# A change to a kernel

A Trainium2 kernel in Tile. Each change is traced through the code before it is run; then its result is given, and at the end why.

## The inputs

From the reference program:

~~~python
D_MODEL = 1024
BATCH = 1
SEQ = 256
DEPTH = 1
HEAD_DIM = 64
N_HEADS_A = D_MODEL // (2 * HEAD_DIM)
N_HEADS_B = D_MODEL // (2 * HEAD_DIM)
WIDTH_A = N_HEADS_A * HEAD_DIM
WIDTH_B = N_HEADS_B * HEAD_DIM
MIX_WIDTH = WIDTH_A + WIDTH_B
N_IDX_HEADS = 8
IDX_DIM = 64
TOPK_MAX = 256
D_FF = 2816
N_BUCKETS = 32
MAX_DISTANCE = 128
SPARSE_BLOCK = 32
SB_BLOCK = 128
N_SUBLAYERS = 3
N_MOD = 3 * N_SUBLAYERS
EPS = 1e-6
IN_SIZES = [WIDTH_A, WIDTH_A, WIDTH_A, N_IDX_HEADS * IDX_DIM, IDX_DIM, N_IDX_HEADS,
            WIDTH_B, WIDTH_B, WIDTH_B]
IN_COLS = sum(IN_SIZES)
IN_SPLITS = list(np.cumsum(IN_SIZES)[:-1])
DEPTH_2 = 2
N_A = DEPTH_2 // 2
N_B = DEPTH_2 - N_A
DIFF_HEADS = 8
DIFF_HEAD_DIM = 64
DIFF_V_DIM = 2 * DIFF_HEAD_DIM
DIFF_QK_WIDTH = DIFF_HEADS * 2 * DIFF_HEAD_DIM
DIFF_V_WIDTH = DIFF_HEADS * DIFF_V_DIM
MLA_HEADS = 8
MLA_NOPE = 128
MLA_ROPE = 64
MLA_V = 128
Q_LORA = 384
KV_LORA = 256
D_FF_2 = 4 * D_MODEL
ROPE_THETA = 10000.0
SUBLN_EPS = 1e-5
def setup_inputs(seed=0):
    out = dict(first_inputs(seed))
    for name, value in second_inputs(seed + 1).items():
        if name != "x":
            out[name + "_2"] = value
    return out
def setup_inputs(seed=0):
    import zlib
    import numpy as np
    out = dict(_drawn_inputs(seed))
    spreads = {}
    factors = {'g_out_b': 3.159,
     'attn_norm_g_2': 3.169,
     'lambda_q2_2': 8.0,
     'lambda_k2_2': 6.884,
     'subln_g_2': 4.569,
     'kv_in_norm_g_2': 8.0,
     'kv_norm_g_2': 8.0,
     'q_norm_g_2': 8.0,
     'mlp_norm_g_2': 2.743,
     'final_norm_g_2': 7.879,
     'lambda_q1_2': 6.194,
     'lambda_k1_2': 3.055}
    for name, (base, spread) in spreads.items():
        noise = np.random.default_rng([zlib.crc32(name.encode()), seed]).standard_normal(out[name].shape)
        drawn = base * np.exp(spread * noise) if base else spread * noise
        out[name] = __import__('jax').numpy.asarray(drawn.astype(out[name].dtype))
    for name, factor in factors.items():
        out[name] = (out[name] * factor).astype(out[name].dtype)
    return out
~~~

## The kernel

This version passes the check below. Parts that the changes do not touch are left out, as marked.

~~~python
import math
from contextlib import ExitStack
import numpy as np
import concourse.bass as bass
import concourse.tile as tile
from concourse import mybir
from concourse._compat import with_exitstack
F32 = mybir.dt.float32
F32R = mybir.dt.float32r
BF16 = mybir.dt.bfloat16
AF = mybir.ActivationFunctionType
ALU = mybir.AluOpType
PSUM = bass.MemoryType.PSUM
DRAM = bass.MemoryType.DRAM
P = 128
S = 256
D = 1024
KD = D // P
# ... lines 19 to 23 left out
EPS = 1e-6
SUBLN_EPS = 1e-5
LAMBDA_INIT = 0.8 - 0.6 * math.exp(-0.0)
WI_SCALE = 512.0 ** -0.5
MLA_SCALE = 192.0 ** -0.5
BIASW = 384
NR = 7
NW = 10
AHEAD = NR - 2
RAWC = 1024
GRP = 6
GRPO = 4
# ... lines 36 to 44 stand in the diff
ASP = 1
MPE = 0
MG = 1
NF = 5
NRAW = 4
M0 = 7
SPARE = (3, 3)
MSP = (2, 0)
MLE = 1
TQ = 1
C_C = 0
C_GPRE = 8
# ... lines 57 to 73 left out
def ffn_seq(M, start, grp, lead=0):
    ops, d = [], 0
    for m in range(start, M):
        ops.append(("up", m))
        for _ in range(0 if m < lead - 1 else 2 if m > start or not start else 0):
            if d < min(m, M - grp):
                ops.append(("dn", d))
                d += 1
    while d < M - grp:
# ... lines 83 to 85 left out
def plan():
# ... lines 87 to 121 left out
    for i, p in enumerate(mix):
        out.append(p)
        due += 0.0 if i < MIXA[0] or MIXA[1] <= i < MIXA[2] else RATE[1] if i < MIXA[1] else RATE[2]
# ... lines 125 to 161 left out
def pack_stream(a):
# ... lines 163 to 167 left out
    o_qa, o_ka, o_va, o_qi, o_ki, _, o_qb, o_kb, o_vb = offs[:9]
    def ktiles(w):
        return w.reshape(w.shape[0] // P, P, w.shape[1]).transpose(1, 0, 2)
    def piece(key):
        n = key[0]
        if n == "ad0":
            _, k, q = key
            w = a["w_ada"][0][512 * q:512 * q + 512]
            w = np.concatenate([w[:, P * k:P * k + P], w[:, D + P * k:D + P * k + P]], axis=1)
        elif n == "s0":
            _, k, q = key
            w = a["w_ffn_up" if q else "w_ffn_gate"][0, 0][P * k:P * k + P, :M0 * P]
        elif n == "f2":
            r = slice(256 * key[1], 256 * key[1] + 256)
            w = np.concatenate([a["w_ffn_gate"][0, 1][r, 0:256], a["w_ffn_up"][0, 1][r, 0:256]], axis=1)
        elif n == "ada":
            _, j, k = key
# ... lines 185 to 189 left out
        elif n == "kiva":
            r = slice(P * key[1], P * key[1] + P)
# ... lines 192 to 199 left out
        elif n == "dv":
            _, j, q = key
            w = a["w_qkv_a_2"][0][256 * q:256 * q + 256, 2048 + 512 * j:2048 + 512 * j + 512]
        elif n == "dqk":
            _, j, q = key
# ... lines 205 to 251 left out
def pack_const():
# ... lines 253 to 262 left out
    for t in range(2):
        r = slice(P * t, P * t + P)
# ... lines 265 to 274 left out
def model_kernel(ctx, tc, x, stream, cols, const, rows, bada, relb, onehot, out):
    nc = tc.nc
    act, dve, pool, pe = nc.scalar, nc.vector, nc.gpsimd, nc.tensor
    cp = ctx.enter_context(tc.tile_pool(name="cp", bufs=1))
    rawp = ctx.enter_context(tc.tile_pool(name="rawp", bufs=NRAW))
    whp = ctx.enter_context(tc.tile_pool(name="whp", bufs=NR))
    wlp = ctx.enter_context(tc.tile_pool(name="wlp", bufs=NR))
    bigp = ctx.enter_context(tc.tile_pool(name="bigp", bufs=6))
    wk = ctx.enter_context(tc.tile_pool(name="wk", bufs=2))
    sm = ctx.enter_context(tc.tile_pool(name="sm", bufs=24))
    dp = ctx.enter_context(tc.tile_pool(name="dp", bufs=1, space=DRAM))
    accp = ctx.enter_context(tc.tile_pool(name="accp", bufs=4, space=PSUM))
    mmp = ctx.enter_context(tc.tile_pool(name="mmp", bufs=4, space=PSUM))
    ctx.enter_context(tc.manual_schedule())
# ... lines 289 to 295 stand in the diff
        return wk.tile([P, S], F32, tag="w256", name=name, bufs=8)
    def w128(name):
        return wk.tile([P, P], F32, tag="w128", name=name, bufs=4)
# ... lines 299 to 305 stand in the diff
            F[m] = (wk.tile([P, S], F32R, tag="fh", name="fh", bufs=NF),
                    wk.tile([P, S], F32R, tag="fl", name="fl", bufs=NF))
    def junk(n):
        return wk.tile([P, 512], BF16, tag="junk", name="junk", bufs=1)[:, 0:n]
    def small(n=1):
        return sm.tile([P, 8], F32, tag="sm", name="sm")[:, 0:n]
    def abank():
        return accp.tile([P, 512], F32, tag="acc", name="acc")
    def bank():
        return mmp.tile([P, 512], F32, tag="mm", name="mm")
    def new_n():
        return big(F32R, "nh"), big(F32R, "nl")
    def new_acc():
        return [[abank() for _ in range(2)] for _ in range(2)]
    def tk(t):
        return slice(t * P, (t + 1) * P)
# ... lines 322 to 337 stand in the diff
    pool.memset(nhalf, -0.5)
# ... lines 339 to 344 stand in the diff
        nc.scalar.dma_start(kc[:, P:NCONST], const[:, P:NCONST])
        nc.gpsimd.dma_start(rb, relb)
        nc.gpsimd.dma_start(oh, onehot)
        nc.gpsimd.dma_start(lamin, rows[:, 4096:4352].broadcast_to([P, S]))
    items, _ = stream_offsets()
    st = {"i": 0, "l": 0, "w": 0, "rel": 0, "lo": "dve", "ahead": AHEAD}
    tiles = {}
    ada_acc = {}
    ada_end = {}
    bg = []
    def load(key, n, off):
        raw = w1k("raw0") if key[0] == "ad0" else rawp.tile([P, RAWC], F32, tag="raw", name="raw")
        nc.sync.dma_start(raw[:, 0:n], stream[off:off + P * n].rearrange("(p w) -> p w", p=P))
        return raw[:, 0:n]
    def ada_item(key, raw):
        if key[0] == "ad0":
            _, k, q = key
            if q == 0:
                ada_acc["a"] = [w256("ada0"), w256("ada1")]
            for j in range(4):
                a = ada_acc["a"][j % 2]
                c = sc[:, 4 * q + j:4 * q + j + 1]
                r = raw[:, j * 2 * P:(j + 1) * 2 * P]
                if q == 0 and j < 2:
                    dve.tensor_scalar(a, r, c, None, op0=ALU.mult)
                else:
                    dve.scalar_tensor_tensor(a, r, c, a, op0=ALU.mult, op1=ALU.add)
            return
        _, j, k = key
        if k == 0:
# ... lines 375 to 384 stand in the diff
                st["lo"] = "dve"
    raws = []
    def pump_one():
        while st["l"] < min(st["i"] + NRAW, len(items)):
            raws.append(load(*items[st["l"]]))
            st["l"] += 1
        key, n, _ = items[st["i"]]
        raw = raws[st["i"]]
        st["i"] += 1
        if key[0] in ("ada", "ad0"):
            ada_item(key, raw)
            return
        if spare and st["w"] - st["rel"] - extra() >= NR:
            b = spare.pop().rearrange("p a b -> p (a b)")
            wh, wl = b[:, 0:RAWC], b[:, RAWC:2 * RAWC]
            spared.add(st["w"])
        else:
            wh = whp.tile([P, RAWC], F32R, tag="wh", name="wh")
            wl = wlp.tile([P, RAWC], F32R, tag="wl", name="wl")
        act.activation(wh[:, 0:n], raw, AF.Copy)
        c = {"dve": n, "alt": n // 2, "pool": 0}[st["lo"]]
        for e, a, b in ((dve, 0, c), (pool, c, n)):
            m = (a + b + 1) // 2 if b - a > 512 and e is pool else b
            for u, v in ((a, m), (m, b)):
                if v > u:
                    e.tensor_tensor(wl[:, u:v], raw[:, u:v], wh[:, u:v].bitcast(F32), op=ALU.subtract)
        st["w"] += 1
        tiles[key] = (wh, wl)
    spare, spared = [], set()
    def extra():
        return sum(i >= st["rel"] for i in spared)
    def pump(ahead=None):
        ahead = st["ahead"] if ahead is None else ahead
        while st["i"] < len(items):
            if items[st["i"]][0][0] not in ("ada", "ad0") and st["w"] >= st["rel"] + ahead + extra():
                if not spare or ahead < NR:
                    break
            pump_one()
    def pump_n(n):
        for _ in range(n):
            if st["i"] < len(items) and (spare or st["w"] < st["rel"] + NR + extra()):
                pump_one()
    def weights(*key):
        while key not in tiles:
            pump_one()
        return tiles[key]
    pending = []
    def tick(rate=2):
        for g in list(bg):
            if next(g, StopIteration) is StopIteration:
# ... lines 435 to 441 left out
    def begin(g):
        if next(g, StopIteration) is not StopIteration:
            bg.append(g)
    def done(rate=2):
        st["rel"] += 1
        tick(rate)
    def mm(o, l, r, start=False):
        pe.matmul(o, l, r, start=start, stop=True, skip_group_check=True)
# ... lines 450 to 454 left out
    def mode_b(os, xh, xl, w, c0, N, first):
        wh, wl = w
        for j, o in enumerate(os):
            mm(o, xh, wh[:, c0 + j * N:c0 + j * N + N], start=first)
        for j, o in enumerate(os):
            mm(o, xh, wl[:, c0 + j * N:c0 + j * N + N])
        for j, o in enumerate(os):
            mm(o, xl, wh[:, c0 + j * N:c0 + j * N + N])
    def down(acc, x_, w, first):
        for t in range(2):
            mode_b(acc[t], x_[0][:, tk(t)], x_[1][:, tk(t)], w, 0, 512, first)
    class Tail:
        def __init__(self, acc, ws, xs, nspare=0, upfront=NR):
            self.acc, self.ws, self.xs, self.gone = acc, ws, xs, {}
            spare.extend(big(F32R, "spare") for _ in range(nspare))
            pump_n(upfront)
        def one(self, j, t, nn):
            x_, (wh, wl) = self.xs[j], self.ws[j]
            c = slice(512 * nn, 512 * nn + 512)
            o = self.acc[t][nn]
            mm(o, x_[0][:, tk(t)], wh[:, c])
            mm(o, x_[0][:, tk(t)], wl[:, c])
            mm(o, x_[1][:, tk(t)], wh[:, c])
        def go(self, t, nn, a=0, b=None):
            b = len(self.ws) if b is None else b
            a, self.gone[t, nn] = max(a, self.gone.get((t, nn), 0)), b
            for j in range(a, b):
# ... lines 482 to 492 stand in the diff
        act.activation(junk(p_.shape[-1]), p_, AF.Square, scale=1.0 / math.sqrt(n) if scale is None else scale,
                       accum_out=acc_)
    def inv_rms(ss, eps=EPS):
        v = small()
        if ss.shape[-1] == 2:
            dve.tensor_scalar(v, ss[:, 0:1], ss[:, 1:2], eps, op0=ALU.add, op1=ALU.add)
        else:
            dve.tensor_scalar(v, ss, eps, None, op0=ALU.add)
        r = small()
        rsqrt(r, v)
        return r
    def rms_of(parts, n, eps=EPS):
        ss = small(len(parts))
        for i, p_ in enumerate(parts):
            square_sum(p_, n, ss[:, i:i + 1])
        return inv_rms(ss, eps)
    def half(t, i):
        return h[t][:, i * 512:(i + 1) * 512]
    def transposes(src, n):
        tp = bank()
        for j in range(n):
            pe.transpose(tp[:, j * P:(j + 1) * P], src[:, j * P:(j + 1) * P], ident)
        return tp
    def gsplit(dh, dl, tp, g):
        act.activation(dh, tp, AF.Copy, scale=g)
        dve.scalar_tensor_tensor(dl, tp, g, dh.bitcast(F32), op0=ALU.mult, op1=ALU.subtract)
    def gsplits(dh, dl, tp, gcol):
        nb = dh.shape[1]
        for j in range(nb):
            act.activation(dh[:, j, :], tp[:, j * P:(j + 1) * P], AF.Copy, scale=cl[:, gcol + j:gcol + j + 1])
# ... lines 523 to 538 stand in the diff
        def __init__(self, acc, G, t):
            self.acc, self.G, self.t = acc[t], G, t
            self.ss, self.u = small(2), [None, None]
        def sq(self, nn):
            square_sum(self.acc[nn], D, self.ss[:, nn:nn + 1])
        def u_(self, nn):
            self.u[nn] = w512("u")
            dve.tensor_tensor(self.u[nn], self.acc[nn], self.G[:, nn * 512:(nn + 1) * 512], op=ALU.mult)
        def a(self, nn):
            self.sq(nn)
            self.u_(nn)
        def b(self):
            self.r = inv_rms(self.ss)
        def c(self, nn):
            hs = half(self.t, nn)
            dve.scalar_tensor_tensor(hs, self.u[nn], self.r, hs, op0=ALU.mult, op1=ALU.add)
    class Pre1:
        def __init__(self, i, n, t):
            self.i, self.n, self.t, self.ss = i, n, t, small(2)
            self.y, self.tp = [None, None], [None, None]
        def stat(self, hf):
# ... lines 560 to 575 stand in the diff
            eng.tensor_tensor(dl, self.y2[hf], dh.bitcast(F32), op=ALU.subtract)
    def enter_block1(tail, acc, G, i, n, mid, table, early, late):
        p0, p1 = Post(acc, G, 0), Post(acc, G, 1)
        q0, q1 = Pre1(i, n, 0), Pre1(i, n, 1)
        tail.go(0, 0)
        p0.a(0)
        tail.go(0, 1)
        p0.sq(1)
        p0.b()
        p0.u_(1)
        p0.c(0)
        table()
        q0.stat(0)
        p0.c(1)
        q0.stat(1)
        q0.r_()
        n = len(tail.ws) - 2
# ... lines 593 to 625 stand in the diff
            return transposes(half(t, hf), 4)
        def E(t, hf, tp, i=0):
            if i < len(pres):
                n, g = pres[i]
                evac_gain(n, t, hf, tp, g)
        def stat(t, hf):
            if stats is not None:
                square_sum(half(t, hf), D, stats[:, 2 * t + hf:2 * t + hf + 1])
        n = len(tail.ws) - TQ
        tail.go(0, 0)
        add(0, 0)
        tail.go(1, 0, 0, n)
# ... lines 638 to 640 left out
        E(0, 0, t00)
        pump_n(each[0])
        E(0, 0, t00, 1)
# ... lines 644 to 648 left out
        E(1, 0, t10)
        pump_n(each[1])
        E(1, 0, t10, 1)
# ... lines 652 to 656 left out
        E(0, 1, t01)
        pump_n(each[2])
        stat(0, 1)
        E(0, 1, t01, 1)
        if early:
            if pres[1:]:
                st["lo"] = "pool"
# ... lines 664 to 666 left out
        for i in range(2):
            for j in range(2):
                c = slice((2 * i + j) * P, (2 * i + j + 1) * P)
                pe.transpose(last[i][:, j * P:(j + 1) * P], half(1, 1)[:, c], ident)
        def e11(pre):
            for n_, g in pre:
                for i in range(2):
                    k = slice(4 + 2 * i, 6 + 2 * i)
                    gsplits(n_[0][:, k, tk(1)], n_[1][:, k, tk(1)], last[i], g + 4 + 2 * i)
# ... lines 676 to 679 left out
    def enter_diff(tail, add, n, g, first, aside):
        def T(t):
            return [transposes(half(t, hf), 4) for hf in range(2)]
        def E(t, tps):
            for hf in range(2):
                evac_gain(n, t, hf, tps[hf], g)
# ... lines 686 to 690 left out
        m = len(tail.ws) - 2
        tail.t1(0, m)
        tps = T(0)
        tail.t1(m)
        E(0, tps)
# ... lines 696 to 698 left out
        tps = T(1)
        first[1]()
        E(1, tps)
        aside(1)
    sc = cp.tile([P, 8], F32, name="sc")
    act.activation(sc, cl[:, C_C:C_C + 8], AF.Silu)
    ac_a = cp.tile([P, 3, 8], F32, name="ac_a")
    ac_b = cp.tile([P, 3, 8], F32, name="ac_b")
    bp1 = cp.tile([P, 72], F32, name="bp1")
    G = {}
    def ada_columns(j, a):
        for _ in range(4 if j == 3 else 2):
            yield
        ps = bank()
        for k in range(8):
            mm(ps[:, 2 * k:2 * k + 1], a[:, k * P:(k + 1) * P], ones[:, 0:1], start=(k == 0))
        v = ps.rearrange("p (k two) -> p k two", two=2)[:, 0:8, 0]
        i, sh = j // 3, j % 3 == 0
        if sh:
            dve.tensor_tensor(ac_b[:, i, :], v, cl[:, C_BADA + 8 * j:C_BADA + 8 * j + 8], op=ALU.add)
        else:
            tmp = small(8)
            dve.tensor_tensor(tmp, v, bp1[:, 8 * j:8 * j + 8], op=ALU.add)
            dve.tensor_tensor(ac_a[:, i, :], tmp, cl[:, C_GPRE + 8 * i:C_GPRE + 8 * i + 8], op=ALU.mult)
    def ada_gate(j, a):
# ... lines 724 to 745 stand in the diff
        ada_end[j] = ada_columns
    for j in (2, 5, 8):
        ada_end[j] = ada_gate
    def swiglu(ps, fh, fl):
        sg = w256("sg")
        act.activation(sg, ps[:, 0:S], AF.Silu)
        dve.tensor_tensor(sg, sg, ps[:, S:2 * S], op=ALU.mult)
        def split():
            act.activation(fh, sg, AF.Copy)
            dve.tensor_tensor(fl, sg, fh.bitcast(F32), op=ALU.subtract)
        return split
    class Ffn2:
        def __init__(self, n):
            self.n, self.ps, self.F, self.sg = n, [None, None], {}, [None, None]
        def mul(self, t, qs):
            if self.ps[t] is None:
                self.ps[t] = bank()
            for q in qs:
                proj_b(self.ps, ("f2",), self.n, q, 512, 2, (t,))
                if t:
                    st["rel"] += 1
                if t and q < 3:
                    tick()
        def act(self, t):
            sg = self.sg[t] = w256("sg")
            ps = self.ps[t]
            act.activation(sg, ps[:, 0:S], AF.Silu)
            dve.tensor_tensor(sg, sg, ps[:, S:2 * S], op=ALU.mult)
        def out(self, t):
            F = self.F
            if t == 0:
                for m in range(2):
                    f_tiles(F, m, NFF)
            tp = transposes(self.sg[t], 2)
            for m in range(2):
                act.activation(F[m][0][:, tk(t)], tp[:, m * P:(m + 1) * P], AF.Copy)
            for m in range(2):
                dve.tensor_tensor(F[m][1][:, tk(t)], tp[:, m * P:(m + 1) * P], F[m][0][:, tk(t)].bitcast(F32),
                                  op=ALU.subtract)
    def ffn_steps(f, n, start, F, acc, ps0=None):
        for op, m in ffn_seq(NFF, start, GRP):
            if op == "up":
                ps = ps0 if m == start and ps0 is not None else bank()
                for c, name in ((0, "g"), (S, "u")):
# ... lines 790 to 792 left out
                    if c:
                        f_tiles(F, m, NFF)
                        sp = swiglu(ps, *F[m])
                        done()
                        sp()
                    else:
                        done()
            else:
                down(acc, F[m], weights("d", f, m), m == 0)
                done()
        last = range(NFF - GRP, NFF)
        return Tail(acc, [weights("d", f, m) for m in last], [F[m] for m in last], SPARE[f])
    def start_ffn():
# ... lines 806 to 824 stand in the diff
        def modulated(k):
            ps = red[0]
            dve.tensor_tensor(ac_b[:, 0, k:k + 1], ps[:, 0:1], cl[:, C_BADA + k:C_BADA + k + 1], op=ALU.add)
            dve.scalar_tensor_tensor(ac_a[:, 0, k:k + 1], ps[:, 2:3], bp1[:, 8 + k:9 + k], cl[:, C_GPRE + k:C_GPRE + k + 1],
                                     op0=ALU.add, op1=ALU.mult)
            y2 = w256("y2")
            act.activation(y2, yT[:, k, :], AF.Identity, scale=ac_a[:, 0, k:k + 1], bias=ac_b[:, 0, k:k + 1])
            act.activation(n[0][:, k, :], y2, AF.Copy)
            dve.tensor_tensor(n[1][:, k, :], y2, n[0][:, k, :].bitcast(F32), op=ALU.subtract)
        def first(k, q):
            w = weights("s0", k, q)
            for m in range(M0):
                mode_a(acc[m][:, q * S:q * S + S], w, m * P, n, k, k == 0 and q == 0)
            st["rel"] += 1
        def pump_s(lo):
# ... lines 840 to 852 stand in the diff
            if k < 7:
                reduce_()
                modulated(k + 1)
            else:
                st["lo"] = "alt"
                pump_one()
                pump_one()
            first(k, 1)
        late_constants()
# ... lines 862 to 871 stand in the diff
        F = {}
        first_ps = [bank() for _ in range(0)]
        def up(m, ps, ks, w):
            for k in ks:
                mode_a(ps[:, 0:S], w, k * P, n, k, k == 0)
        def relu2(m, ps):
            f_tiles(F, m, NFF2)
            rl, ff = w256("rl"), w256("ff")
            act.activation(rl, ps[:, 0:S], AF.Relu)
            dve.tensor_tensor(ff, rl, rl, op=ALU.mult)
            def split():
                act.activation(F[m][0], ff, AF.Copy)
                dve.tensor_tensor(F[m][1], ff, F[m][0].bitcast(F32), op=ALU.subtract)
            return split
# ... lines 886 to 903 left out
        for _ in range(MF):
            done()
        st["lo"] = "dve"
        rr = []
        for t in range(2):
            r = rms_of([half(t, 0), half(t, 1)], D)
            r2 = cp.tile([P, 1], F32, name=f"r2_{l}_{t}")
            dve.tensor_tensor(r2, r, r, op=ALU.mult)
            rr.append(r2)
        acc = new_acc()
        for op, m in ffn_seq(NFF2, 0, GRP, MF):
# ... lines 915 to 922 left out
            else:
                down(acc, F[m], weights("dn", l, m), m == 0)
                done()
        last = range(NFF2 - GRP, NFF2)
        tail = Tail(acc, [weights("dn", l, m) for m in last], [F[m] for m in last], MSP[l])
        def add_out(t, nn):
            hs = half(t, nn)
            dve.scalar_tensor_tensor(hs, acc[t][nn], rr[t], hs, op0=ALU.mult, op1=ALU.add)
        return tail, add_out
    def position_bias(biasT):
        for _ in range(12):
            yield
        for d, s_ in ((identb, ident), (cmaskb, cmask), (smaskb, kc[:, K_SM:K_SM + P])):
            pool.tensor_copy(d, s_)
        ps = bank()
        mm(ps[0:8, 0:BIASW], rb, oh, start=True)
        v = w512("biasv")[0:8, 0:BIASW]
# ... lines 940 to 942 left out
        for _ in range(6):
            yield
        flat = scr.rearrange("h p u -> h (p u)")[:, 127:127 + P * (BIASW - 1)]
        nc.gpsimd.dma_start(biasT, flat.rearrange("h (p u) -> p h u", u=BIASW - 1)[:, :, 0:S])
    def proj_b(ps, name, n, q, N, per, ts, rel=True):
        w = weights(*name, q)
        for t in ts:
            for kk in range(per):
                k = per * q + kk
                mode_b([ps[t][:, 0:N]], n[0][:, k, tk(t)], n[1][:, k, tk(t)], w, N * kk, N, k == 0)
    BLK = ((1, 0, S), (0, S, P))
    def mixers(tail, acc0, biasT):
        n = new_n()
        nh, nl = n
        A, B = [None, None], [None, None]
        def kiva(k, t):
            w = weights("kiva", k)
# ... lines 960 to 971 stand in the diff
            st["rel"] += 1
            pump(3)
        for k in range(G5, 8):
            kiva(k, 0)
            kiva(k, 1)
        st["ahead"] = 3
        va = w1k("va").rearrange("p (a b) -> p a b", a=2)
        flags = {}
        kiT = cp.tile([P, S], F32, name="kiT")
        wis = [cp.tile([P, 8], F32, name=f"wi{t}") for t in range(2)]
        def keys():
            kd = []
            rs = [rms_of([A[t][:, 0:64]], 64) for t in range(2)]
            for t in range(2):
                dve.tensor_scalar(wis[t], A[t][:, 64:72], WI_SCALE, None, op0=ALU.mult)
                act.activation(va[:, t, 0:220], A[t][:, 72:292], AF.Copy)
                kt = w128("kt")
                for j in range(2):
                    dve.tensor_scalar(kt[:, 64 * j:64 * j + 64], A[t][:, 0:64], rs[t], None, op0=ALU.mult)
                kd.append(kt)
            for t in range(2):
                act.activation(va[:, t, 220:512], B[t][:, 0:292], AF.Copy)
            yield
            tp = bank()
            for t in range(2):
                pe.transpose(tp[:, tk(t)], kd[t], ident)
            act.activation(kiT, tp[:, 0:S], AF.Copy, scale=cl[:, C_KIDX:C_KIDX + 1])
        begin(keys())
        st["rel"] += 1
        pump()
        qiT = w1k("qiT").rearrange("p (a b) -> p a b", a=4)
# ... lines 1003 to 1006 left out
        selb = [cp.tile([P, S], BF16, name=f"selb{t}") for t in range(2)]
        def scores(m):
            rls = []
            for j in range(2):
                pr = slice(64 * j, 64 * j + 64)
                ps = bank()
                for t, c0, W in BLK:
                    mm(ps[:, c0:c0 + W], qiT[pr, m, tk(t)], kiT[pr, 0:W], start=(t == 1))
                rl = w512("rl")
                act.activation(rl[:, 0:3 * P], ps[:, 0:3 * P], AF.Relu)
                rls.append(rl)
            for j in range(2):
                for t, c0, W in BLK:
                    dve.scalar_tensor_tensor(z[t][:, 0:W], rls[j][:, c0:c0 + W], wis[t][:, 2 * m + j:2 * m + j + 1],
                                             z[t][:, 0:W], op0=ALU.mult, op1=ALU.add)
# ... lines 1022 to 1024 left out
            yield
        def topk():
            st["lo"] = "pool"
            for i in range(TOPK // 8):
                m8 = [small(8) for _ in range(2)]
# ... lines 1030 to 1035 left out
                if i % TR == TR - 1:
                    yield
            st["lo"] = "alt"
            yield
            for t in (1, 0):
                W = P * (t + 1)
                sel = w256("sel")
                dve.tensor_scalar(sel[:, 0:W], z[t][:, 0:W], TAKEN, NEG, op0=ALU.not_equal, op1=ALU.mult)
# ... lines 1044 to 1046 left out
            for _ in range(YS):
                yield
            flags["sel"] = True
        for m in range(4):
# ... lines 1051 to 1054 left out
            act.activation(qiT[:, m, :], ps[:, 0:S], AF.Copy)
            done()
            bg.append(scores(m))
        oa = w1k("oa")
        n_done = {"a": 0}
        def mix_out(parts, gcol, d):
            rs = [rms_of(parts[t], 512) for t in range(2)]
            ys = []
            for t in range(2):
                y = w512("yo")
                c = 0
                for p_ in parts[t]:
                    dve.tensor_scalar(y[:, c:c + p_.shape[-1]], p_, rs[t], None, op0=ALU.mult)
                    c += p_.shape[-1]
                ys.append(y)
            yield
            for t in range(2):
                tp = transposes(ys[t], 4)
                gsplits(d[:, 0:4, tk(t)], d[:, 4:8, tk(t)], tp, gcol)
            flags[gcol] = True
        def dsa_pair(m):
            qk = flags["qa", m]
            rsum = small(4)
            es = []
            for j in range(2):
                hd = 2 * m + j
                pr = slice(64 * j, 64 * j + 64)
                ps = abank()
                s = w512("s")
                for t, c0, W in BLK:
                    mm(ps[:, c0:c0 + W], identb, selb[t][:, 0:W], start=(t == 1))
                    mm(ps[:, c0:c0 + W], qk[pr, 0, tk(t)], qk[pr, 1, 0:W])
                mx, nm = small(2), small(2)
                for t, c0, W in BLK:
                    c = slice(c0, c0 + W)
                    dve.tensor_tensor_reduce(out=s[:, c], in0=ps[:, c], in1=biasT[:, hd, S - W:S], scale=1.0,
                                             scalar=-3.0e38, op0=ALU.add, op1=ALU.max, accum_out=mx[:, t:t + 1])
                dve.tensor_scalar(nm, mx, -1.0, None, op0=ALU.mult)
                for t, c0, W in BLK:
                    c = slice(c0, c0 + W)
                    act.activation(s[:, c], s[:, c], AF.Exp, bias=nm[:, t:t + 1],
# ... lines 1096 to 1111 left out
            rs = small(4)
# ... lines 1113 to 1173 left out
        ps = [abank() for _ in range(2)]
# ... lines 1175 to 1180 left out
        acc = new_acc()
# ... lines 1182 to 1213 left out
    def rope(o, ps, nh_, cs):
        t1 = w512("t1")[:, 0:64 * nh_].rearrange("p (a b) -> p a b", b=64)
# ... lines 1216 to 1229 left out
    def lambdas():
        jk = w128("ljk")[:, 0:64]
        d, e = small(2), small(2)
        for i in range(2):
            dve.tensor_tensor_reduce(out=jk, in0=lamin[:, 128 * i:128 * i + 64], in1=lamin[:, 128 * i + 64:128 * i + 128],
                                     scale=1.0, scalar=0.0, op0=ALU.mult, op1=ALU.add, accum_out=d[:, i:i + 1])
        act.activation(e, d, AF.Exp)
        dve.scalar_tensor_tensor(nlam, e[:, 1:2], -LAMBDA_INIT, e[:, 0:1], op0=ALU.add, op1=ALU.subtract)
    def diff_attention(tail, add):
# ... lines 1239 to 1277 left out
        def head(hd):
# ... lines 1279 to 1312 left out
            rsm, ss, va_, r, rf = small(2), small(2), small(2), small(2), small(2)
# ... lines 1314 to 1321 left out
            ys = []
# ... lines 1323 to 1359 left out
    def attention_out(name, oT, flags):
        acc = new_acc()
# ... lines 1362 to 1369 left out
        tail = Tail(acc, [weights(name, k) for k in range(8 - GRPO, 8)], xs[8 - GRPO:], ASP, 0)
# ... lines 1371 to 1381 left out
    def latent_attention(tail, add):
# ... lines 1383 to 1406 left out
        def lora(ps, nb, gcol, name, extra=None):
            d = big(F32R, name)
            cs, ss, v_, r = [], small(2), small(2), small(2)
# ... lines 1410 to 1448 left out
        qps = [abank() for _ in range(2)]
# ... lines 1450 to 1459 left out
        for k in range(2):
            down(vps, (ckv[0][:, k, :], ckv[1][:, k, :]), weights("ukvv", k), k == 0)
            if k == 1:
                for t in range(2):
                    for j in range(2):
                        act.activation(v[:, t, j * 512:(j + 1) * 512], vps[t][j], AF.Copy)
            done()
        knT = big(F32, "knT")
        def k_nope(q):
            w = weights("ukn", q)
            for i in range(2):
# ... lines 1471 to 1475 left out
                act.activation(knT[:, hd:hd + 2, :], ps.rearrange("p (a b) -> p a b", a=2), AF.Copy)
# ... lines 1477 to 1482 left out
        qrT = w1k("qrT").rearrange("p (a b) -> p a b", a=4)
        qnT = big(F32, "qnT")
        ps = [abank() for _ in range(2)]
        tq = [kc[:, K_ROPE + P * t:K_ROPE + P * t + P].rearrange("p (a b) -> p a b", a=2) for t in range(2)]
        def q_rope():
            ros = []
            for t in range(2):
                ro = w512("ro")
                rope(ro, ps[t], 8, tq[t])
                ros.append(ro)
            yield
            yield
            for t in range(2):
                tp = transposes(ros[t], 4)
                act.activation(qrT[:, :, tk(t)], tp.rearrange("p (a b) -> p a b", a=4), AF.Copy, scale=MLA_SCALE)
            flags["qr"] = True
        for i in range(2):
            w = weights("uqr", i)
            for k in ((0, 1), (2,))[i]:
                for t in range(2):
                    mode_b([ps[t]], cq[0][:, k, tk(t)], cq[1][:, k, tk(t)], w, 512 * (k % 2), 512, k == 0)
# ... lines 1504 to 1507 left out
        def head(hd):
            pr = slice(64 * (hd % 2), 64 * (hd % 2) + 64)
            su = small(2)
            lg = bank()
            s = w512("s")
            for t, c0, W in BLK:
                mm(lg[:, c0:c0 + W], qnT[:, hd, tk(t)], knT[:, hd, 0:W], start=(t == 1))
                mm(lg[:, c0 + W - P:c0 + W], identb, cmaskb)
            for t, c0, W in BLK:
                mm(lg[:, c0:c0 + W], qrT[pr, hd // 2, tk(t)], krT[pr, 0:W])
            softmax_bank(s, lg, [su[:, t:t + 1] for t in range(2)])
            yield
            tp = transposes(s, 3)
            aT = w512("aT3")
            act.activation(aT[:, 0:3 * P], tp[:, 0:3 * P], AF.Copy)
            rs = small(2)
            dve.reciprocal(rs, su)
            yield
            op = bank()
            ec = slice(hd * P, (hd + 1) * P)
# ... lines 1528 to 1530 left out
            ys = []
            for t in range(2):
                y = w128("ym")
                dve.tensor_scalar(y, op[:, tk(t)], rs[:, t:t + 1], None, op0=ALU.mult)
                ys.append(y)
            yield
            tp = bank()
            for t in range(2):
                pe.transpose(tp[:, tk(t)], ys[t], ident)
            act.activation(oT[0][:, hd, :], tp[:, 0:S], AF.Copy)
            dve.tensor_tensor(oT[1][:, hd, :], tp[:, 0:S], oT[0][:, hd, :].bitcast(F32), op=ALU.subtract)
# ... lines 1542 to 1545 left out
        def q_nope(q):
# ... lines 1547 to 1551 left out
            act.activation(qnT[:, 2 * q:2 * q + 2, :], p_.rearrange("p (a b) -> p a b", a=2), AF.Copy, scale=MLA_SCALE)
            flags["qn", q] = True
            done(2)
        q_nope(0)
        q_nope(1)
        k_nope(1)
        q_nope(2)
        q_nope(3)
        return attention_out("wob", oT, flags)
    n, F, ps = start_ffn()
    biasT = big(F32, "biasT")
    bg.append(position_bias(biasT))
    acc = new_acc()
    tail = ffn_steps(0, n, M0, F, acc, ps)
    tail, acc1 = mixers(tail, acc, biasT)
# ... lines 1567 to 1573 stand in the diff
    f2.mul(1, (2, 3))
    f2.act(1)
    tick()
    def f2_out():
        yield
        f2.out(1)
    begin(f2_out())
    acc = new_acc()
    tail = ffn_steps(1, n, 2, f2.F, acc)
    p = [Post(acc, G[2], t) for t in range(2)]
    def add_post(t, nn):
        p[t].a(nn)
        if nn == 1:
# ... lines 1587 to 1589 left out
    tail, add = diff_attention(tail, add_post)
    tail, add = mlp(0, tail, add, None)
    tail, add = latent_attention(tail, add)
    tail, add = mlp(1, tail, add, None)
    fg = w1k("fg")
    nc.gpsimd.dma_start(fg, rows[:, 3072:4096].broadcast_to([P, 1024]))
    for t in range(2):
        ss = small(2)
        for nn in range(2):
            tail.go(t, nn)
            add(t, nn)
            square_sum(half(t, nn), D, ss[:, nn:nn + 1])
        r = inv_rms(ss)
        for nn in range(2):
            o = w512("fo")
            c = slice(nn * 512, (nn + 1) * 512)
            dve.scalar_tensor_tensor(o, half(t, nn), r, fg[:, c], op0=ALU.mult, op1=ALU.mult)
            nc.sync.dma_start(out[tk(t), c], o)
def kernel(**inputs):
# ... lines 1609 to 1614 left out
    arrays = {
        "in_x_dram": np.ascontiguousarray(a["x"].reshape(S, D)),
# ... lines 1617 to 1620 left out
        "in_b_ada_dram": np.ascontiguousarray(a["b_ada"].reshape(9, D)),
# ... lines 1622 to 1626 left out
    args.append(nc.dram_tensor("out_0_dram", (S, D), F32, kind="ExternalOutput").ap())
# ... lines 1628 to 1630 left out
    return r.results[0]["out_0_dram"].reshape(1, S, D)
~~~

## The check

Each version is built for the chip and then run in the instruction-level simulator with its race detector on. The run must end, and the outputs must be finite and agree with the reference within bounds. A version can fail by a data race, a semaphore race, a deadlock, NaN or inf, wrong values, a read of memory that it has not written, or a refusal by the build. The simulator fills memory that was never written with NaN and refuses most reads of bytes that still belong to an earlier tile. Tile gives a tile its slot at its first write; tiles of one tag take their slots in the order in which the code first writes them, while other ready work may be reordered; a deadlock over slots is found when the kernel is built.

## Change 1, to the kernel above

~~~diff
--- before.py
+++ after.py
@@ -36,9 +36,21 @@
 MF = 4
 RATE = (0.5, 1.0, 1.0, 0.5)
 BQ = 1
-YS = 1
+YS = 2
 TR = 2
 MIXA = (10, 20, 20)
+YA = (0, 0)
+MB = 6
+NW1 = 4
+EL1 = (2, 1)
+EL2 = (2, 1)
+G4 = 5
+G5A = 7
+NNF = 1
+LLO = "alt"
+GSP = {2: 1, 8: 1}
+SUMA = 0
+LO0 = "pool"
 YH = (1, 1, 1, 1, 1)
 AUP = 2
 EACH = (1, 1, 1)
@@ -289,7 +301,7 @@
     def big(dt, name):
         return bigp.tile([P, 8, S], dt, tag="big", name=name)
     def w1k(name):
-        return wk.tile([P, D], F32, tag="w1k", name=name, bufs=5)
+        return wk.tile([P, D], F32, tag="w1k", name=name, bufs=NW1)
     def w512(name):
         return wk.tile([P, 512], F32, tag="w512", name=name, bufs=NW)
     def w256(name):
@@ -299,7 +311,7 @@
     def f_tiles(F, m, M):
         if M - GRP <= m < M - GRP + 2:
             if m == M - GRP:
-                F["x"] = wk.tile([P, D], F32R, tag="w1k", name="fx", bufs=5)
+                F["x"] = wk.tile([P, D], F32R, tag="w1k", name="fx", bufs=NW1)
             c = 512 * (m - M + GRP)
             F[m] = F["x"][:, c:c + S], F["x"][:, c + S:c + 2 * S]
         else:
@@ -322,16 +334,20 @@
     cl = cp.tile([P, NCOLS], F32, name="cl")
     nc.sync.dma_start(cl, cols)
     h = [cp.tile([P, D], F32, name=f"h{t}") for t in range(2)]
-    nc.sync.dma_start(h[0], x[tk(0), :])
+    for i in range(2):
+        nc.sync.dma_start(h[0][:, 512 * i:512 * i + 512], x[tk(0), 512 * i:512 * i + 512])
     kc = cp.tile([P, NCONST], F32, name="kc")
     nc.scalar.dma_start(kc[:, 0:P], const[:, 0:P])
-    nc.scalar.dma_start(h[1], x[tk(1), :])
+    for i in range(2):
+        nc.sync.dma_start(h[1][:, 512 * i:512 * i + 512], x[tk(1), 512 * i:512 * i + 512])
     lamin = cp.tile([P, S], F32, name="lamin")
     ident = kc[:, K_ID:K_ID + P]
     cmask = kc[:, K_CM:K_CM + P]
     lneg = kc[:, K_L:K_L + P]
     ones = cp.tile([P, P], F32, name="ones")
     pool.memset(ones, 1.0)
+    onesr = cp.tile([P, P], F32R, name="onesr")
+    pool.tensor_copy(onesr, ones)
     nones = cp.tile([P, P], F32, name="nones")
     pool.memset(nones, -1.0)
     nhalf = cp.tile([P, 4], F32, name="nhalf")
@@ -339,6 +355,9 @@
     identb = cp.tile([P, P], BF16, name="identb")
     cmaskb = cp.tile([P, P], BF16, name="cmaskb")
     smaskb = cp.tile([P, P], BF16, name="smaskb")
+    bz = cp.tile([P, D], F32, name="bz")
+    pool.memset(bz, 0.0)
+    nc.sync.dma_start(bz[0:1, :], bada[2:3, :])
     rb = cp.tile([32, 8], F32, name="rb")
     oh = w512("oh")[0:32, 0:BIASW]
     def late_constants():
@@ -375,10 +394,12 @@
             ada_acc[j] = w1k("ada")
         a = ada_acc[j]
         c = sc[:, k:k + 1]
-        if k == 0:
+        if k == 0 and j % 3 < 2:
             dve.tensor_scalar(a, raw, c, None, op0=ALU.mult)
         else:
-            dve.scalar_tensor_tensor(a, raw, c, a, op0=ALU.mult, op1=ALU.add)
+            dve.scalar_tensor_tensor(a, raw, c, a if k else bz, op0=ALU.mult, op1=ALU.add)
+        if k == 1 and j in (2, 5):
+            nc.sync.dma_start(bz[0:1, :], bada[j + 3:j + 4, :])
         if k == 7:
             bg.append(ada_end[j](j, a))
             if j == 4:
@@ -482,11 +503,12 @@
                 self.one(j, t, nn)
                 if (t, nn) == (1, 1):
                     st["rel"] += 1
-        def t1(self, a=0, b=None):
-            for j in range(a, len(self.ws) if b is None else b):
-                for nn in range(2):
-                    self.one(j, 1, nn)
-                st["rel"] += 1
+        def t1(self, a=0, b=None, apart=False):
+            js = range(a, len(self.ws) if b is None else b)
+            for j, nn in [(j, nn) for nn in range(2) for j in js] if apart else [(j, nn) for j in js for nn in range(2)]:
+                self.one(j, 1, nn)
+                if nn:
+                    st["rel"] += 1
     def rsqrt(o, v):
         pool.tensor_tensor(o, v, nhalf[:, 0:v.shape[-1]], op=ALU.pow)
     def square_sum(p_, n, acc_, scale=None):
@@ -523,16 +545,12 @@
         for j in range(nb):
             dve.scalar_tensor_tensor(dl[:, j, :], tp[:, j * P:(j + 1) * P], cl[:, gcol + j:gcol + j + 1],
                                      dh[:, j, :].bitcast(F32), op0=ALU.mult, op1=ALU.subtract)
-    def mod(i, hf, tp, on_act):
-        y2 = w512("y2").rearrange("p (a b) -> p a b", a=4)
-        for j in range(4):
-            k = 4 * hf + j
-            a, b = ac_a[:, i, k:k + 1], ac_b[:, i, k:k + 1]
-            if on_act:
-                act.activation(y2[:, j, :], tp[:, j * P:(j + 1) * P], AF.Identity, scale=a, bias=b)
-            else:
-                dve.tensor_scalar(y2[:, j, :], tp[:, j * P:(j + 1) * P], a, b, op0=ALU.mult, op1=ALU.add)
-        return y2
+    def mod(i, k, y2, tp, on_act):
+        a, b = ac_a[:, i, k:k + 1], ac_b[:, i, k:k + 1]
+        if on_act:
+            act.activation(y2, tp, AF.Identity, scale=a, bias=b)
+        else:
+            dve.tensor_scalar(y2, tp, a, b, op0=ALU.mult, op1=ALU.add)
     def evac_gain(n, t, hf, tp, gcol):
         gsplits(n[0][:, 4 * hf:4 * hf + 4, tk(t)], n[1][:, 4 * hf:4 * hf + 4, tk(t)], tp, gcol + 4 * hf)
     class Post:
@@ -560,16 +578,19 @@
             square_sum(half(self.t, hf), D, self.ss[:, hf:hf + 1])
         def r_(self):
             self.r = inv_rms(self.ss)
-        def yy(self, hf):
+        def yy(self, hf, on_act):
             self.y[hf] = w512("y")
-            if hf:
+            if on_act:
                 act.activation(self.y[hf], half(self.t, hf), AF.Copy, scale=self.r)
             else:
                 dve.tensor_scalar(self.y[hf], half(self.t, hf), self.r, None, op0=ALU.mult)
         def T(self, hf):
             self.tp[hf] = transposes(self.y[hf], 4)
-        def M(self):
-            self.y2 = [mod(self.i, hf, self.tp[hf], hf == 1) for hf in range(2)]
+        def M(self, a=0, b=8):
+            if a == 0:
+                self.y2 = [w512("y2").rearrange("p (a b) -> p a b", a=4) for _ in range(2)]
+            for k in range(a, b):
+                mod(self.i, k, self.y2[k // 4][:, k % 4, :], self.tp[k // 4][:, k % 4 * P:k % 4 * P + P], k >= 4)
         def E(self, hf, eng):
             dh, dl = (x_[:, 4 * hf:4 * hf + 4, tk(self.t)] for x_ in self.n)
             act.activation(dh, self.y2[hf], AF.Copy)
@@ -593,33 +614,38 @@
         tail.t1(0, n)
         st["lo"] = "pool"
         pump_n(early)
-        q0.yy(0)
-        q0.yy(1)
+        q0.yy(0, False)
+        q0.yy(1, YA[0])
         q0.T(0)
         q0.T(1)
-        tail.t1(n)
+        tail.t1(n, None, NNF)
         q0.M()
+        if NNF:
+            p1.u_(0)
         q0.E(0, dve)
-        q0.E(1, pool)
-        p1.a(0)
+        p1.sq(0)
         p1.sq(1)
         p1.b()
+        if not NNF:
+            p1.u_(0)
+        q0.E(1, pool)
         p1.u_(1)
         p1.c(0)
         q1.stat(0)
         p1.c(1)
         q1.stat(1)
         q1.r_()
-        q1.yy(0)
-        q1.yy(1)
-        st["lo"] = "dve"
+        q1.yy(0, False)
+        q1.yy(1, YA[1])
+        st["lo"] = LLO
         pump_n(late)
         mid[0]()
         q1.T(0)
         q1.T(1)
-        q1.M()
+        q1.M(0, MB)
         mid[1]()
         q1.E(0, dve)
+        q1.M(MB)
         q1.E(1, pool)
     def enter_block2(tail, add, pres, first, stats=None, early=0, each=(0, 0, 0)):
         def T(t, hf):
@@ -724,22 +750,22 @@
         i = j // 3
         gp = w1k("gp")
         nc.sync.dma_start(gp, rows[:, 1024 * i:1024 * i + 1024].broadcast_to([P, 1024]))
-        br = w1k("br")
-        nc.sync.dma_start(br[0:1, :], bada[j:j + 1, :])
-        yield
-        nq = BQ if j == 5 else 1
-        for q in range(nq):
-            c = slice(1024 // nq * q, 1024 // nq * (q + 1))
-            pool.tensor_tensor(a[0:1, c], a[0:1, c], br[0:1, c], op=ALU.add)
-            if q < nq - 1:
-                yield
+        if j in GSP:
+            yield
+            ah, al = (wk.tile([P, D], F32R, tag="w1k", name=x_, bufs=NW1) for x_ in ("ah", "al"))
+            act.activation(ah, a, AF.Copy)
+            (pool if GSP[j] else dve).tensor_tensor(al, a, ah.bitcast(F32), op=ALU.subtract)
         for _ in range(4):
             yield
         g = wk.tile([P, D], F32, tag="G", name="G", bufs=1)
         for n in range(2):
             c = slice(n * 512, (n + 1) * 512)
             ps = bank()
-            mm(ps, ones, a[:, c], start=True)
+            if j in GSP:
+                mm(ps, onesr, ah[:, c], start=True)
+                mm(ps, onesr, al[:, c])
+            else:
+                mm(ps, ones, a[:, c], start=True)
             dve.scalar_tensor_tensor(g[:, c], ps, 1.0 if i == 1 else 0.5, gp[:, c], op0=ALU.mult, op1=ALU.mult)
         G[i] = g
     for j in (3, 4, 6, 7):
@@ -806,19 +832,32 @@
         n = new_n()
         yT = big(F32, "yT")
         dve.tensor_scalar(bp1, cl[:, C_BADA:C_BADA + 72], 1.0, None, op0=ALU.add)
-        rs = [rms_of([half(t, 0), half(t, 1)], D) for t in range(2)]
+        ss = [small(2) for _ in range(2)]
         for t in range(2):
             for hf in range(2):
-                y = w512("y")
-                dve.tensor_scalar(y, half(t, hf), rs[t], None, op0=ALU.mult)
-                tp = transposes(y, 4)
-                act.activation(yT[:, 4 * hf:4 * hf + 4, tk(t)], tp.rearrange("p (a b) -> p a b", a=4), AF.Copy)
-            pump_one()
+                square_sum(half(t, hf), D, ss[t][:, hf:hf + 1])
+        tps = []
+        for t in range(2):
+            r = inv_rms(ss[t])
+            ys = [w512("y") for _ in range(2)]
+            for hf in range(2):
+                if t:
+                    act.activation(ys[hf], half(t, hf), AF.Copy, scale=r)
+                else:
+                    dve.tensor_scalar(ys[hf], half(t, hf), r, None, op0=ALU.mult)
+            tps += [transposes(ys[hf], 4) for hf in range(2)]
+        pump_one()
+        pump_one()
+        for i, tp in enumerate(tps):
+            act.activation(yT[:, 4 * (i % 2):4 * (i % 2) + 4, tk(i // 2)], tp.rearrange("p (a b) -> p a b", a=4), AF.Copy)
         acc = [abank() for _ in range(4)] + [bank() for _ in range(M0 - 4)]
         red = [None]
-        def reduce_():
+        def reduce_(one=0):
             ps = red[0] = bank()
-            for i in range(2):
+            a = ada_acc["a"][0]
+            if one:
+                dve.tensor_tensor(a, a, ada_acc["a"][1], op=ALU.add)
+            for i in range(2 - one):
                 a = ada_acc["a"][i]
                 mm(ps[:, 0:1], a[:, 0:P], ones[:, 0:1], start=(i == 0))
                 mm(ps[:, 2:3], a[:, P:2 * P], ones[:, 0:1])
@@ -840,13 +879,13 @@
             st["lo"] = lo
             pump_one()
         pump_s("pool")
-        reduce_()
+        reduce_(SUMA)
         modulated(0)
         for k in range(8):
             if k < 7:
                 pump_one()
                 pump_one()
-            pump_s("dve")
+            pump_s(LO0)
             if k < 7:
                 pump_s("pool")
             first(k, 0)
@@ -862,10 +901,14 @@
         Fh, Fl = big(F32R, "Fh"), big(F32R, "Fl")
         F = {m: (Fh[:, m, :], Fl[:, m, :]) for m in range(M0)}
         ps = bank()
+        split = None
         for m in list(range(4, M0)) + list(range(4)):
-            swiglu(acc[m], *F[m])()
+            split, before = swiglu(acc[m], *F[m]), split
+            if before:
+                before()
             if st["w"] < st["rel"] + AHEAD:
                 pump_one()
+        split()
         return n, F, ps
     def mlp(l, tail, add, next_rr):
         n = new_n()
@@ -960,12 +1003,12 @@
             if A[t] is None:
                 A[t], B[t] = abank(), abank()
             mode_b([A[t][:, 0:292], B[t][:, 0:292]], nh[:, k, tk(t)], nl[:, k, tk(t)], w, 0, 292, k == 0)
-        G5 = 7
+        G5 = G5A
         def mid(a, b):
             for k in range(a, b):
                 kiva(k, 0)
-        enter_block1(tail, acc0, G[0], 1, n, (lambda: mid(0, 5), lambda: mid(5, G5)),
-                     lambda: act.preload_act_table_set("natural_log_exp_and_others"), 2, 1)
+        enter_block1(tail, acc0, G[0], 1, n, (lambda: mid(0, G4), lambda: mid(G4, G5)),
+                     lambda: act.preload_act_table_set("natural_log_exp_and_others"), *EL1)
         st["lo"] = "alt"
         for k in range(G5):
             kiva(k, 1)
@@ -1567,7 +1610,7 @@
     n = new_n()
     f2 = Ffn2(n)
     enter_block1(tail, acc1, G[1], 2, n, (lambda: f2.mul(0, (0, 1, 2)), lambda: f2.mul(0, (3,))),
-                 lambda: act.preload_act_table(AF.Silu), 1, 0)
+                 lambda: act.preload_act_table(AF.Silu), *EL2)
     f2.act(0)
     f2.mul(1, (0, 1))
     f2.out(0)
~~~

### Trace

1. The diff, hunk by hunk.
 - Constants: YS 1→2; new `NW1 = 4`, `EL1`, `EL2`, `G4`, `G5A`, `MB`, `GSP` and others.
 - `w1k` and `fx`: tag "w1k" goes from 5 to 4 slots.
 - `h[0]`, `h[1]` are loaded by halves on sync. New `onesr` (F32R, 512 B) and `bz` (4 KiB, zeroed, row 0 from `bada[2]`).
 - `ada_item`: gates start from `bz`; row 0 is refilled at k = 1.
 - `t1` gains `apart`.
 - `mod`, `M` are split per column tile, `yy` gains `on_act`; `enter_block1` is reordered.
 - `ada_gate`: `br` and its add are removed; `ah`/`al` come in for j = 2, 8.
 - `start_ffn`: four transposes are held at once, the statistics reordered, and the swiglu splits delayed by one.
 - `kiva` bounds are renamed; EL2 is (2, 1) instead of (1, 0).

2. Halved `h` loads. Columns 0:512 and 512:1024 of each [128,1024] tile are covered, with i = 0, 1 and matching source columns. Closed.

3. Who writes `bz` before its first read? `pool.memset(bz, 0.0)` covers all 128 rows; then `nc.sync.dma_start(bz[0:1, :], bada[2:3, :])` overwrites row 0, and Tile orders the two. At j = 2, k = 0, `j % 3 < 2` is false, so `a = raw*c + bz`. At k = 1 `a if k else bz` gives `a`. The gate's all-ones matmul sums over partitions, so row 0's bias enters every output row once, as the old add into `a[0:1]` did.

4. Refill of `bz`. j = 2, k = 1 loads `bada[5:6]`; j = 5, k = 1 loads `bada[8:9]`. Each comes after the k = 0 read in program order, so the write-after-read is tracked, and the next gate reads the new row if gates run 2, 5, 8. The uses G[0], G[1], G[2] agree with that order; the lines of `plan` that fix it are left out. For j = 3, 4, 6, 7 the plain multiply remains. The sync queue waits there on an earlier DVE instruction fed by earlier loads. No cycle.

5. `onesr`, `ah`, `al` in the PE. `pool.tensor_copy(onesr, ones)` writes SBUF only, legal for GpSimd. `act.activation(ah, a, AF.Copy)` and a subtract into `al` have the form of `wh`/`wl`. Two matmuls, `start=True` then accumulate, go into one 512-column bank: 2 KiB, the limit the Trainium skill gives in its PSUM page. ah + al recovers `a` closely, so the values stand.

6. Is the "w1k" tag with 4 slots a deadlock? Users: `raw0`, `ada`, `gp`, `ah`, `al`, `fx`, `va`, `qiT`, `oa`, `vb`, `QK`, `qrT`, `fg`.
 Start: `st["l"] < min(st["i"] + NRAW, …)` keeps at most four loads ahead. With i = 4, load 7 takes the slot of item 0, whose consumer was issued in an earlier pump. Closed.

7. Gate j = 2: could `al` find no slot? `a`, `gp`, `ah`, `al` are exactly four. `al` frees `a` only after it is written, so a fifth tile first written before `al` would block for ever. The candidate is ada j = 3, k = 0. At RATE[0] = 0.5, an ada item follows every second weight. `pump` admits about one weight per `done()`: the tick that pumps (2, 7), the next that issues `gp` and pumps one weight, then the one that writes `ah` and `al`, all before (3, 0) is due. Afterwards `a` is free, so `gp`, `ah`, `al`, ada 3 make four. `fx` is first written at m = 16, much later than the gate's matmul. The exact spacing sits in left-out lines; the printed rate leaves it no spare tick.

8. Gate j = 8 in the second FFN, RATE[3] = 0.5: no later ada tile follows. `fx` comes at m = 16, roughly 36 releases in, while eight items at 0.5 take about 16. `a`, `gp`, `ah`, `al` fit.

9. Gate j = 5 in the mixers, not in GSP. `br` is gone, so it needs `a` and `gp`. Ada 5 starts at piece 10 (`MIXA`), one per piece, so k = 7 is near piece 17 or 18, pumped with ahead 3 at about release 14 or 15. Ada 6 comes one tick later, giving a5, `gp`, a6 and `va`: four. Is `qiT` still live? kiva takes 8 releases and the four qi pieces 4, so `scores(3)` runs around release 13, before `gp` is needed. `oa` comes after `topk`, which yields 4 times for its 8 rounds with TR = 2. By then a5 and `gp` are gone. The count fits with nothing to spare.

10. `start_ffn` banks. Four transposes fill all four "mm" slots; the four yT copies on ScalarE follow with no later dependency, and the next first write, `red[0]` in `reduce_`, waits only for the first copy. `acc[4..6]` get slots at `first(0, 0)`: three plus `red` is four, as formerly. Two pumps in all, as in the old loop. `ss` pairs go to `inv_rms`, whose two-column branch adds both halves and eps, as `rms_of` did. `y` takes four of ten w512 slots.

11. Delayed split. `split, before = swiglu(...), split` runs the previous split, and `split()` after the loop does the last. All seven F tiles are written before use; two live `sg` tiles fit in eight w256 slots.

12. `enter_block1`. `apart` visits all j for nn = 0 and then nn = 1, raising `rel` on nn = 1 only: the same two increments. `p1.u_(0)` reads `acc[1][0]` after its matmuls; Square and multiply on one bank are two engines reading it, which the Trainium skill's PSUM page counts as a collision, but Tile serializes engines on a bank. `q1.M(0, 6)` allocates both y2 tiles and fills k = 0..5; `E(0)` reads k = 0..3; `M(6, 8)` fills the rest before `E(1)`. No unwritten read.

13. Banks across `mid[1]`: with f2, `ps[0]` plus two q1 transposes make three of four, and `f2.mul(0, …)` runs no tick. `q1.M(MB)` needs nothing from `mid[1]`. The EL2 pumps are guarded by `st["w"] < st["rel"] + NR + extra()`. G4 and G5A equal the old 5 and 7.

14. YS = 2 delays `flags["sel"]` by one tick; the waiting lines are left out. Space: +4 KiB +512 B −4 KiB per partition, a growth of 512 B.

15. Nothing found is a certain fault. The riskiest access is `al`'s first write in the four-slot tag, closed by RATE 0.5 keeping the next `ada` behind it and by the removal of `br`. A slot deadlock is the leading remaining risk; the forecast is a pass.

Verdict before the run: it passes the check (chance of passing: 77 in 100).

### Result

The version passed the check.

## Why change 1 passed

A near version deadlocked:

~~~text
DeadlockException: Deadlock detected!
Tile ah_3119 (needed by I-3120, InstActivation from kernel.py::756) is waiting for a slot of tag 'w1k' of pool 'wk' (bufs=4); all of that tag's slots are held by ada_2710, ada_3079, gp_3068, va_2741.
Tile raw_3218 (needed by I-3219, InstDMACopy from kernel.py::376) is waiting for a slot of tag 'raw' (without tag= or offset=, a tile's tag is its name) of pool 'rawp' (bufs=4); all of that tag's slots are held by raw_3027, raw_3077, raw_3129, raw_3177.
If the tiles on a line above must be live at the same time, raise bufs= for their tag or give some of them another tag.
  line 1672, in kernel: with tile.TileContext(nc) as tc:
~~~

From that version to this one:

~~~diff
--- before.py
+++ after.py
@@ -37,7 +37,7 @@
 RATE = (0.5, 1.0, 1.0, 0.5)
 BQ = 1
-YS = 1
+YS = 2
 TR = 2
-MIXA = (8, 20, 20)
+MIXA = (10, 20, 20)
 YA = (0, 0)
 MB = 6
@@ -49,5 +49,5 @@
 NNF = 1
 LLO = "alt"
-GSP = {2: 1, 5: 1, 8: 1}
+GSP = {2: 1, 8: 1}
 SUMA = 0
 LO0 = "pool"
@@ -753,7 +753,6 @@
         if j in GSP:
             yield
-            ah = w1k("ah").bitcast(F32R)
+            ah, al = (wk.tile([P, D], F32R, tag="w1k", name=x_, bufs=NW1) for x_ in ("ah", "al"))
             act.activation(ah, a, AF.Copy)
-            al = a.bitcast(F32R)
             (pool if GSP[j] else dve).tensor_tensor(al, a, ah.bitcast(F32), op=ALU.subtract)
         for _ in range(4):
~~~

A tight place is gate 5, whose tiles share the four "w1k" slots with `va` and the next ada tile.

The near version had `GSP = {2: 1, 5: 1, 8: 1}`, so `ada_gate` also took `ah` at j = 5. Its message lists the holders `ada_2710`, `ada_3079`, `gp_3068` and `va_2741`. By id order they are likely ada 5, ada 6, gate 5's `gp` and the mixers' `va`.

`ah_3119` is first written after all four. `ada_2710` and `gp_3068` would be free only after gate 5, which needs `ah`. `va` is needed by attention issued later. Ada 6 needs further raw loads, and `raw_3218` finds all four raw slots held. Nothing is freed.

`GSP = {2: 1, 8: 1}` sends j = 5 to `mm(ps, ones, a[:, c], start=True)`, which reads `a` itself. The gate then adds only `gp`, and the same four tiles fit.

`MIXA`, `YS` and the `al` tile changed in the same step. Which of them would be enough alone was not run, but the blocked tile `ah` exists only where j is in `GSP`.

The rule comes from the message: a tag's tiles that are live together must fit its `bufs`.

On a chip. No chip run of this version is shown, and a pass in the simulator leaves that open.

The trace in hindsight. Step 9 decided it: gate 5 is "not in GSP", and a5, `gp`, a6 and `va` make four. Those match the message's holders as read by id order, which supports that count. `qiT` is not among them, which supports its being free by then.

Step 8 is false: "roughly 36 releases" before `fx`. The printed `ffn_seq` with start 2 gives 14 ups of two releases and 15 downs before `up` 16, which is 43. The later point only eases the slots.

Step 13 gives only half of the guard in `pump_n`: the printed condition is `spare or st["w"] < st["rel"] + NR + extra()`, so a spare tile also admits a pump.

Step 7 rests on left-out `plan` and `tick` lines, and step 9's release numbers do too. The pass settles gates 2 and 8 for this build.

To carry over. When a pool tag loses a slot and a helper gains a tile of that tag, list, for every call of the helper, which tiles of the tag are live at the new tile's first write, including those that only later code frees.
